# A change to a kernel

A Trainium2 kernel in Tile for eight cores. Each change is traced through the code before it is run; then its result is given, and at the end why.

## The inputs

From the reference program:

~~~python
D_MODEL = 1024
BATCH = 1
SEQ = 1024
DEPTH = 1
D_MIX = D_MODEL
GDN_HEADS = 4
GDN_HEAD_DIM = 128
GDN_WIDTH = GDN_HEADS * GDN_HEAD_DIM
POOL_WINDOWS = (2, 4, 8, 16)
POOL_GROUPS = len(POOL_WINDOWS)
POOL_WIDTH = D_MIX - GDN_WIDTH
POOL_GROUP_DIM = POOL_WIDTH // POOL_GROUPS
CONV_K = 4
CHUNK = 64
D_FF = ((8 * D_MODEL // 3 + 255) // 256) * 256
D_IN = 4 * GDN_WIDTH + 2 * GDN_HEADS + POOL_WIDTH
N_MOD = 9
EPS = 1e-6
kernel_name = "hybrid_gdn_pool_macaron_adaln"
_drawn_inputs = setup_float32
def setup_float32(seed: int = 0) -> dict:
    key = jax.random.key(0)
    ks = jax.random.split(key, 24)
    f32 = jnp.float32
    L, D = DEPTH, D_MODEL
    def nrm(k, shape, scale):
        return jax.random.normal(k, shape, f32) * scale
    def gain(k, shape):
        return 1.0 + 0.02 * jax.random.normal(k, shape, f32)
    dt = jnp.exp(jax.random.uniform(ks[11], (L, GDN_HEADS), f32, np.log(1e-3), np.log(1e-1)))
    return {
        "x": nrm(ks[0], (BATCH, SEQ, D), 1.0),
        "c": nrm(ks[1], (BATCH, D), 1.0),
        "w_ada": nrm(ks[2], (L, D, N_MOD * D), 0.5 * D ** -0.5),
        "b_ada": nrm(ks[3], (L, N_MOD * D), 0.01),
        "norm_ffn1": gain(ks[4], (L, D)),
        "ffn1_gate": nrm(ks[5], (L, D, D_FF), D ** -0.5),
        "ffn1_up": nrm(ks[6], (L, D, D_FF), D ** -0.5),
        "ffn1_down": nrm(ks[7], (L, D_FF, D), D_FF ** -0.5),
        "norm_mix": gain(ks[8], (L, D)),
        "w_in": nrm(ks[9], (L, D, D_IN), D ** -0.5),
        "conv_w": nrm(ks[10], (L, CONV_K, 3 * GDN_WIDTH), CONV_K ** -0.5),
        "a_log": jnp.log(jax.random.uniform(ks[12], (L, GDN_HEADS), f32, 1.0, 16.0)),
        "dt_bias": dt + jnp.log(-jnp.expm1(-dt)),
        "gdn_norm": gain(ks[13], (L, GDN_HEAD_DIM)),
        "pool_w": nrm(ks[14], (L, POOL_GROUPS, POOL_GROUP_DIM, POOL_GROUP_DIM), POOL_GROUP_DIM ** -0.5),
        "pool_scale": gain(ks[15], (L, POOL_WIDTH)),
        "w_out": nrm(ks[16], (L, D_MIX, D), D_MIX ** -0.5),
        "norm_ffn2": gain(ks[17], (L, D)),
        "ffn2_gate": nrm(ks[18], (L, D, D_FF), D ** -0.5),
        "ffn2_up": nrm(ks[19], (L, D, D_FF), D ** -0.5),
        "ffn2_down": nrm(ks[20], (L, D_FF, D), D_FF ** -0.5),
        "final_norm": gain(ks[21], (D,)),
    }
def setup_float32(seed=0):
    import zlib
    import numpy as np
    out = dict(_drawn_inputs(seed))
    spreads = {}
    factors = {'b_ada': 5.518,
     'norm_ffn1': 8.0,
     'norm_mix': 8.0,
     'a_log': 2.745,
     'gdn_norm': 38.744,
     'pool_scale': 28.714,
     'norm_ffn2': 40.699,
     'final_norm': 7.84}
    for name, (base, spread) in spreads.items():
        noise = np.random.default_rng([zlib.crc32(name.encode()), seed]).standard_normal(out[name].shape)
        drawn = base * np.exp(spread * noise) if base else spread * noise
        out[name] = __import__('jax').numpy.asarray(drawn.astype(out[name].dtype))
    for name, factor in factors.items():
        out[name] = (out[name] * factor).astype(out[name].dtype)
    return out
def setup_inputs():
    return {k: jnp.asarray(v).astype(jnp.bfloat16) for k, v in setup_float32(0).items()}
~~~

## The kernel

This version passes the check below. Parts that the changes do not touch are left out, as marked.

~~~python
import itertools
import math
import concourse.bass as bass
from concourse import mybir
from concourse.libnrt import PhysicalAddress, get_dma_mask_from_physical, logical_to_physical_core_id
BF = mybir.dt.bfloat16
F32 = mybir.dt.float32
I32 = mybir.dt.int32
AF = mybir.ActivationFunctionType
ALU = mybir.AluOpType
AX = mybir.AxisListType
GROUPS = [list(range(8))]
ALL = ("core_a", "core_b", "hbm")
EPS = 1e-6
HL = 16
TE = 128 + HL
OW = 1026
SENDS = ((0, 640), (640, 896), (896, OW))
COLS = [0, 320, 640, 896, 1024]
DIAGS = [t * 12 + b + h for b in (4, 8, 0) for h in range(4) for t in range(4)]
PRE = 132
KSTEPS = [[(3 * r + c, r) for r in range(7)] + ([(21, 7)] if c == 2 else []) for c in range(3)]
def input_shard_spec():
    return {"w_ada": (None, ALL, None), "c": (None, ALL)}
# ... lines 25 to 38 left out
def _body(tc, nc, pid, ins, outs, cp, bp, aw, ap, wp, op, pp, pq):
    def bank(name, dtype=F32):
        return pp.tile([128, 512 if dtype == F32 else 1024], dtype, tag="bank", name=name)
    def bank2(name, dtype=F32):
        return pq.tile([128, 512 if dtype == F32 else 1024], dtype, tag="bank2", name=name)
    def H(t, h):
        return t[:, h * 128:(h + 1) * 128]
    def pv(t, n):
        return t.rearrange("p (h t) -> p h t", h=n)
    def W(name, shape, dtype, offset):
        return aw.tile(shape, dtype, name=name, offset=offset)
    def P(name, shape, dtype, offset):
        return ap.tile(shape, dtype, name=name, offset=offset)
    def exchange(out, in_, **kw):
        with tc.collective(replica_groups=GROUPS, shared_outs=[out], sems=1) as cc:
            (recv,) = cc.sems
            inc = cc.remote_dma_broadcast_einops(out, in_, remote_sem=recv, **kw)
            cc.wait_inc(recv, inc, acquire=[out])
    def dep(later, earlier, sync=True):
        tc.add_manual_dep(later.ins, earlier.ins.name, mybir.DependencyInfo(
            mybir.DependencyClass.Sync if sync else mybir.DependencyClass.NoSync, mybir.DependencyReason.DATA), reason="order")
    tab = {"load": None, "users": []}
    def table(name):
        ld = nc.scalar.preload_act_table_set(name)
        for ins_ in tab["users"]:
            dep(ld, ins_, False)
        tab["load"], tab["users"] = ld, []
    def act_t(*a, **kw):
        ins_ = nc.scalar.activation(*a, **kw)
        dep(ins_, tab["load"], False)
        tab["users"].append(ins_)
        return ins_
    loads = []
    def load(out, in_, lag=3):
        ins_ = nc.sync.dma_start(out=out, in_=in_)
        if lag and len(loads) >= lag:
            dep(ins_, loads[-lag])
        loads.append(ins_)
        return ins_
    table("natural_log_exp_and_others")
    c_sb = cp.tile([128, 1], BF, name="c_sb")
    nc.sync.dma_start(out=c_sb[:], in_=ins["c"][:].rearrange("o p -> p o"))
    xt = bp.tile([128, 8 * OW], BF, name="xt", tag="xt")[:, 0:8192].rearrange("p (i d) -> p i d", d=1024)
# ... lines 82 to 87 left out
    rowa = cp.tile([128, 128], BF, name="rowa")
# ... lines 89 to 94 left out
    g1 = bp.tile([128, 8, 384], BF, name="g1", tag="gw")
    u1 = bp.tile([128, 8, 384], BF, name="u1", tag="uw")
# ... lines 97 to 99 left out
    rowb = cp.tile([32, 128], BF, name="rowb")
# ... lines 101 to 105 left out
    crow = cp.tile([48, 128], BF, name="crow")
# ... lines 107 to 113 left out
    alog = cp.tile([128, 4], BF, name="alog")
    nc.sync.dma_start(out=alog[:], in_=ins["a_log"][0].partition_broadcast(128))
    dtb = cp.tile([128, 4], BF, name="dtb")
# ... lines 117 to 119 left out
    wd1 = bp.tile([128, 22, 1024], BF, name="wd1", tag="wd")
# ... lines 121 to 123 left out
    pw = bp.tile([128, 4, 128], BF, name="pw")
    load(pw[:], ins["pool_w"][0].rearrange("g i o -> i g o"))
    fnb = bp.tile([128, 1024], BF, name="fnb")
    load(fnb[:], ins["final_norm"][:].partition_broadcast(128))
    wsrc = cp.tile([128, 256], BF, name="wsrc")
    nc.gpsimd.memset(wsrc[:], 0.0)
    identf = cp.tile([128, 128], F32, name="identf")
# ... lines 131 to 133 left out
    ident = cp.tile([128, 128], BF, name="ident")
# ... lines 135 to 137 left out
    epst = cp.tile([128, 1], F32, name="epst")
    nc.vector.memset(epst[:], EPS)
    qbias = cp.tile([128, 1], F32, name="qbias")
    nc.vector.memset(qbias[:], -0.5 * math.log(128.0))
    onec = cp.tile([128, 1], F32, name="onec")
    nc.vector.memset(onec[:], 1.0)
    ones = cp.tile([128, 128], BF, name="ones")
    nc.vector.memset(ones[:], 1.0)
    ce = cp.tile([128, 1], F32, name="ce")
# ... lines 147 to 150 left out
    cs = cp.tile([128, 1], BF, name="cs")
    nc.vector.tensor_tensor(cs[:], ce[:], c_sb[:], op=ALU.mult)
    modc = cp.tile([128, 72], F32, name="modc")
    vec = cp.tile([128, 101], F32, name="vec")
    def modpart(lo, hi, nm, wada, base):
        n = hi - lo
        ps = bank("ps_mod" + nm)
        for j in range(n):
            nc.tensor.matmul(ps[:, j:j + 1], lhsT=wada[:, (lo + j - base) * 128:(lo + j - base + 1) * 128], rhs=cs[:],
                             start=True, stop=True)
        part = cp.tile([128, n], F32, name="mpart" + nm)
        cpy = (nc.scalar.copy if lo == 0 else nc.vector.tensor_copy)(part[:], ps[:, 0:n])
        every = cp.tile([128, 8, n], F32, name="mevery" + nm)
        exchange(every[:], part[:], repeat="R p f -> S p R f")
        return every, cpy
    def modsum(lo, hi, every):
        i1 = nc.vector.tensor_reduce(modc[:, lo:hi], every[:].rearrange("p r f -> p f r"), axis=AX.X, op=ALU.add)
        i2 = nc.vector.tensor_tensor(modc[:, lo:hi], modc[:, lo:hi], vec[:, lo:hi], op=ALU.add)
        return i1, i2
    sc = cp.tile([128, 3, 8], F32, name="sc")
    def scales(i, m, v):
        return nc.vector.scalar_tensor_tensor(sc[:, i], modc[:, m * 8:m * 8 + 8], 1.0, vec[:, v:v + 8],
                                              op0=ALU.add, op1=ALU.mult)
    def warm(n, after=None, bk=None):
        ps = (bk or bank)("warm")
        mm = after
        for _ in range(n):
            m1 = nc.tensor.matmul(ps[:, 0:256], lhsT=ones[:], rhs=wsrc[:], start=True, stop=True)
            if mm is not None:
                dep(m1, mm, False)
            mm = m1
        return mm
    warm(22)
    everya, cpya = modpart(0, 16, "a", wadaA, 0)
    last = {}
    warm(6)
    for ld in early:
# ... lines 188 to 192 left out
    ss = cp.tile([128, 8], F32, name="ss")
    sh3 = cp.tile([128, 2, 2], F32, name="sh3")
    rs = cp.tile([128, 8], F32, name="rs")
    hT = P("hT", [128, 8, 1024], BF, 0)
    pgs1 = [None] * 3
    def order(*ins_):
        for a_, b_ in zip(ins_, ins_[1:]):
            dep(b_, a_, False)
    def rstd(gs):
        act_t(rs[:, gs], ss[:, gs], AF.Ln, scale=1.0 / 1024, bias=epst[:])
        last["rs"] = act_t(rs[:, gs], rs[:, gs], AF.Exp, scale=-0.5)
    def square_v(out, in_, acc):
        return nc.vector.scalar_tensor_tensor(out, in_, 1.0, in_, op0=ALU.mult, op1=ALU.mult, accum_out=acc)
    def scaled(eng, n, lo=0, hi=1024):
        return eng.tensor_scalar(xt[:, n, lo:hi], xt[:, n, lo:hi], rs[:, n:n + 1], 0.0, op0=ALU.mult, op1=ALU.add)
# ... lines 208 to 270 left out
    def gate_up(gt, ut, rhs, width, nm, place, recvs, pgs):
        hl = width - 128
        acts = [place("act%s%d" % (nm, c), [128, 8, width], BF, 16384 + c * 16 * width) for c in range(3)]
        def gate(c, hf):
            pgs[c] = bank("ps_g%d" % c)
            for k in range(8):
                nc.tensor.matmul(pgs[c][:], lhsT=gt[:, k, c * 128:(c + 1) * 128], rhs=rhs(k, hf),
                                 start=k == 0, stop=k == 7)
        def up(c, hf):
# ... lines 280 to 284 left out
            sg = wp.tile([128, 512], BF, name="sg")
# ... lines 286 to 317 left out
    nega = cp.tile([128, 4], F32, name="nega")
# ... lines 319 to 331 left out
    cw = cp.tile([128, 48], F32, name="cw")
# ... lines 333 to 337 left out
    tri = cp.tile([128, 128], BF, name="tri")
# ... lines 339 to 343 left out
    masknb = cp.tile([128, 128], BF, name="masknb")
    nc.gpsimd.tensor_copy(masknb[:], maskn[:])
    maskt = cp.tile([128, 128], F32, name="maskt")
# ... lines 347 to 358 left out
    lmask = cp.tile([128, 7, 128], BF, name="lmask")
# ... lines 360 to 362 left out
    flagt = cp.tile([128, 8], F32, name="flagt")
    nc.vector.memset(flagt[:, 0:1], 0.0)
    nc.vector.memset(flagt[:, 1:8], 1.0)
    flag = cp.tile([128, 1], F32, name="flag")
# ... lines 367 to 369 left out
    invc = cp.tile([128, 4, 128], F32, name="invc")
    flagn = cp.tile([128, 1], F32, name="flagn")
# ... lines 372 to 382 left out
    def load_win(*cols):
        for lo_, hi_ in cols:
            for k in (0, 4):
                load(win[:, k:k + 4, lo_:hi_], winv[:, k:k + 4, lo_:hi_])
    load_win((2048, 2304), (512, 768), (768, 1024), (1024, 1280), (1280, 1536))
    next(ffn1)
    xoT = op.tile([128, 8, TE], BF, name="xoT")
    hm = cp.tile([128, 2, 8], F32, name="hm")
# ... lines 391 to 394 left out
    dw = bp.tile([128, 8 * OW], BF, name="dw", tag="xt")
# ... lines 396 to 402 left out
    load_win((2304, 2568), (0, 256), (256, 512), (1536, 1792), (1792, 2048))
    for n, t in enumerate(DIAGS):
        (nc.vector if n % 4 == 0 else nc.gpsimd).tensor_scalar(diag[:, t], ident[:], cw[:, t:t + 1], 0.0, op0=ALU.mult, op1=ALU.add)
    for q in range(2):
        ps = bank2("ps_xo", BF)
        for k in range(4):
            nc.tensor.transpose(ps[:, k * 128:(k + 1) * 128], xo[:, (4 * q + k) * 128:(4 * q + k + 1) * 128], ident[:])
        nc.vector.tensor_copy(xoT[:, 4 * q:4 * q + 4, HL:TE], ps[:, 0:512].rearrange("p (k t) -> p k t", t=128))
    ps = bank2("ps_xh", BF)
    for k in range(8):
        nc.tensor.transpose(ps[:, k * HL:(k + 1) * HL], xh[:, k * 128:(k + 1) * 128], ident[0:HL, 0:HL])
# ... lines 414 to 416 left out
    JB = [(0, 3), (3, 6), (6, 8)]
    dps = [bank("ps_d%d" % b) for b in range(3)]
    for c in range(2):
        for n, (g, r) in enumerate(KSTEPS[c]):
            for b, (j0, j1) in enumerate(JB):
                for j in range(j0, j1):
                    nc.tensor.matmul(dps[b][:, (j - j0) * TE:(j - j0 + 1) * TE],
                                     lhsT=wd1[:, g, j * 128:(j + 1) * 128], rhs=rc1[c][:, r, :],
                                     start=(c == 0 and n == 0 and j == j0), stop=False)
    x1T = op.tile([128, 8, TE], F32, name="x1T")
    for b, (j0, j1) in enumerate(JB):
        for j in range(j0, j1):
            for n, (g, r) in enumerate(KSTEPS[2]):
                nc.tensor.matmul(dps[b][:, (j - j0) * TE:(j - j0 + 1) * TE],
                                 lhsT=wd1[:, g, j * 128:(j + 1) * 128], rhs=rc1[2][:, r, :],
                                 start=False, stop=(j == j1 - 1 and n == 7))
        for j in range(j0, j1):
            nc.vector.scalar_tensor_tensor(x1T[:, j], dps[b][:, (j - j0) * TE:(j - j0 + 1) * TE], hm[:, 0, j:j + 1],
                                           xoT[:, j], op0=ALU.mult, op1=ALU.add)
    everyc = cp.tile([128, 8, 32], F32, name="everyc")
    def late_mod(after):
        n = 32
        ps = bank2("ps_modc")
        for j in range(n):
            src = wadaB1[:, j * 128:(j + 1) * 128] if j < 16 else wadaB2[:, (j - 16) * 128:(j - 15) * 128]
            mm = nc.tensor.matmul(ps[:, j:j + 1], lhsT=src, rhs=cs[:], start=True, stop=True)
            dep(mm, after, False)
            after = mm
        partc = cp.tile([128, n], F32, name="partc")
        nc.vector.tensor_copy(partc[:], ps[:, 0:n])
        exchange(everyc[:], partc[:], repeat="R p f -> S p R f")
        return after
    def norm_T(xT, w, si, shift, out, nm):
        ps = bank("ps_n" + nm)
        pieces = JB if nm == "2" else [(0, 4), (6, 8), (4, 6)]
        for n, (j0, j1) in enumerate(pieces):
            sq = P("sqn3", [128, 256], BF, 37376) if nm == "3" and n == 2 else wp.tile([128, 512], BF, name="sqn")
            so, si_ = sq[:, 0:(j1 - j0) * w], xT[:, j0:j1].rearrange("p j t -> p (j t)")
            if nm == "3" and n == 2:
                nc.vector.tensor_tensor(so, si_, si_, op=ALU.mult)
            else:
                nc.scalar.activation(so, si_, AF.Square)
            for j in range(j0, j1):
                mm = nc.tensor.matmul(ps[:, 0:w], lhsT=ones[:], rhs=sq[:, (j - j0) * w:(j - j0 + 1) * w],
                                      start=(n == 0 and j == j0), stop=(n == len(pieces) - 1 and j == j1 - 1))
            if nm == "2" and j0 == 3:
                late_mod(mm)
        last["nm"] = mm
        warm(12, mm) if nm == "2" else warm(4, m8_part(mm))
        rstd = op.tile([128, TE], F32, name="rstd")
        act_t(rstd[:, 0:w], ps[:, 0:w], AF.Ln, scale=1.0 / 1024, bias=epst[:])
        act_t(rstd[:, 0:w], rstd[:, 0:w], AF.Exp, scale=-0.5)
        tmps, vecs = [], []
        for q in range(4):
            tmp = P("tmpn%d" % q, [128, 2, TE], BF, (20576 if nm == "2" else 32768) + 576 * q)
            tmps.append(tmp)
            vecs.append(nc.vector.tensor_tensor(tmp[:, :, 0:w], xT[:, 2 * q:2 * q + 2],
                                                rstd[:, 0:w].unsqueeze(1).to_broadcast([128, 2, w]), op=ALU.mult))
        for j in range(8):
            b_ = modc[:, shift * 8 + j:shift * 8 + j + 1]
            a_ = sc[:, si, j:j + 1]
            t_ = tmps[j // 2][:, j % 2, 0:w]
            if j in (0, 2, 4):
                last["na"] = nc.scalar.activation(out[:, j], t_, AF.Identity, bias=b_, scale=a_)
                tab["users"].append(last["na"])
            elif j in (1, 3):
                nc.gpsimd.tensor_scalar(out[:, j], t_, a_, b_, op0=ALU.mult, op1=ALU.add)
            else:
                last["nv"] = nc.vector.tensor_scalar(out[:, j], t_, a_, b_, op0=ALU.mult, op1=ALU.add)
                vecs.append(last["nv"])
        order(*vecs)
    h2T = op.tile([128, 8, TE], BF, name="h2T")
# ... lines 489 to 493 left out
    g2 = bp.tile([128, 8, 256], BF, name="g2", tag="gw")
    u2 = bp.tile([128, 8, 256], BF, name="u2", tag="uw")
    for m in range(8):
        load(wo[:, m], wov[:, m])
    for t_, v_ in ((g2, gv2), (u2, uv2)):
        for k in range(0, 8, 4):
            load(t_[:, k:k + 4], v_[:, k:k + 4, bass.ds(pid * 256, 256)])
    wdx = bp.tile([128, 22528], BF, name="wdx", tag="wd")
    gl = wdx[:, 0:6144].rearrange("p (k f) -> p k f", f=768)
    ul = wdx[:, 6144:12288].rearrange("p (k f) -> p k f", f=768)
    lul = []
    for t_, v_ in ((gl, gv2), (ul, uv2)):
        for k in range(8):
            lul.append(load(t_[:, k], v_[:, k, 2048:2816]))
    wda = wdx[:, 12288:22528].rearrange("p (g d) -> p g d", d=1024)
    wdv2 = ins["ffn2_down"][0].rearrange("(g p) d -> p g d", p=128)
    wrow = {}
    held = []
    for n, g in enumerate([16, 17, 18, 19, 20, 21, 0, 2, 4, 6]):
        wrow[g] = wda[:, n]
        held.append(load(wda[:, n], wdv2[:, g]))
    ps = bank2("ps_ba")
    for k in range(8):
        nc.tensor.matmul(ps[:, 0:8], lhsT=h2T[:, k, HL:TE], rhs=win[:, k, 2048:2056], start=k == 0, stop=k == 7)
    y = cp.tile([128, 8], F32, name="y")
    nc.vector.tensor_scalar(y[:, 0:4], ps[:, 0:4], -1.0, None, op0=ALU.mult)
    nc.vector.tensor_tensor(y[:, 4:8], ps[:, 4:8], dtb[:], op=ALU.add)
    ya = cp.tile([128, 8], F32, name="ya")
# ... lines 522 to 524 left out
    sp = cp.tile([128, 8], F32, name="sp")
    nc.vector.scalar_tensor_tensor(sp[:], y[:], 0.0, ya[:], op0=ALU.max, op1=ALU.add)
    gg = cp.tile([128, 4], F32, name="gg")
    nc.vector.tensor_tensor(gg[:], sp[:, 4:8], nega[:], op=ALU.mult)
    gh = cp.tile([128, 2, 4], BF, name="gh")
    nc.vector.tensor_copy(gh[:, 0], gg[:])
    nc.vector.tensor_tensor(gh[:, 1], gg[:], gh[:, 0], op=ALU.subtract)
    ghn = cp.tile([128, 2, 4], BF, name="ghn")
    nc.vector.tensor_scalar(ghn[:], gh[:], -1.0, None, op0=ALU.mult)
    table("exp_and_others")
    beta = cp.tile([128, 4], F32, name="beta")
    act_t(beta[:], sp[:, 0:4], AF.Exp, scale=-1.0)
    pre = P("pre", [128, 12, PRE], BF, 16384)
    def run(gen):
        for _ in gen:
            pass
    def project(ch, bk, ev=None):
        ps = bk("ps_pj%d" % ch)
        for m in range(2):
            for k in range(8):
                mm = nc.tensor.matmul(ps[:, m * PRE:(m + 1) * PRE], lhsT=win[:, k, (ch + m) * 128:(ch + m + 1) * 128],
                                 rhs=h2T[:, k, TE - PRE:TE], start=(m == 0 and k == 0), stop=(m == 1 and k == 7))
                if m * k < 7:
                    yield mm
        src = ps[:, 0:2 * PRE].rearrange("p (m t) -> p m t", t=PRE)
        i1 = nc.vector.tensor_scalar(pre[:, ch:ch + 2, 0:4], src[:, :, 0:4], flag[:], None, op0=ALU.mult)
        if ch >= 8:
            vq(i1)
        (ev or nc.scalar.copy)(pre[:, ch:ch + 2, 4:PRE], src[:, :, 4:PRE])
        yield mm
    conv_last = [None]
    def conv(ch, bk, dst, n):
        ps = bk("ps_cv%d" % ch)
        for h in range(n):
            for t in range(4):
                mm = nc.tensor.matmul(H(ps, h), lhsT=diag[:, t * 12 + ch + h], rhs=pre[:, ch + h, t + 1:t + 129],
                                      start=(h == 0 and t == 0), stop=(h == n - 1 and t == 3))
                if h < n - 1 or t < 3:
                    yield mm
        th = wp.tile([128, 512], F32, name="ri")
# ... lines 565 to 574 left out
    for p in range(2):
        run(conv(4 + 2 * p, bank, kS[:, p * 256:(p + 1) * 256], 2))
    ps = bank2("ps_gc")
    for n in range(2):
        nc.tensor.matmul(ps[:, 0:4], lhsT=tri[:], rhs=gh[:, n], start=n == 0, stop=n == 1)
    for n in range(2):
        nc.tensor.matmul(ps[:, 4:8], lhsT=ones[:], rhs=gh[:, n], start=n == 0, stop=n == 1)
    tt = cp.tile([128, 12], F32, name="tt")
    nc.vector.tensor_copy(tt[:, 0:8], ps[:, 0:8])
    nc.vector.tensor_tensor(tt[:, 8:12], tt[:, 4:8], tt[:, 0:4], op=ALU.subtract)
    et = cp.tile([128, 12], F32, name="et")
    bege = cp.tile([128, 4], F32, name="bege")
    decn = P("decn", [128, 512], BF, 21600)
    M = P("M", [128, 512], BF, 37376)
    Lm = P("Lm", [128, 6, 512], BF, 30208)
    L6 = P("L6", [128, 512], BF, 36352)
    def LV(b):
        return L6 if b == 6 else Lm[:, b]
    kd = P("kd", [128, 4, 128], BF, 38400)
    ruw = P("ruw", [128, 4, 256], BF, 39424)
    brk2 = cp.tile([128, 4], F32, name="brk2")
    rk2 = cp.tile([128, 4], F32, name="rk2")
    ssk = cp.tile([128, 4], F32, name="ssk")
# ... lines 598 to 600 left out
    for p in range(2):
# ... lines 602 to 610 left out
        sq = wp.tile([128, 256], BF, name="sqk")
# ... lines 612 to 624 left out
    etb = cp.tile([128, 4], BF, name="etb")
    def level(b, p, eng):
        return eng.tensor_tensor(pv(LV(b)[:, p * 256:(p + 1) * 256], 2), pv(M[:, p * 256:(p + 1) * 256], 2),
                                 lmask[:, b].unsqueeze(1).to_broadcast([128, 2, 128]), op=ALU.mult)
    vchain = [None]
    def vq(ins_):
        if vchain[0] is not None:
            dep(ins_, vchain[0], False)
        vchain[0] = ins_
        return ins_
    def invert_ssk(p):
        h2 = slice(2 * p, 2 * p + 2)
        dep(vq(nc.vector.tensor_scalar(ssk[:, h2], psG[p][:, 256:258], 4.0 * EPS, None, op0=ALU.add)), actd[p])
        vq(nc.vector.reciprocal(rk2[:, h2], ssk[:, h2]))
        vq(nc.vector.tensor_tensor(brk2[:, h2], rk2[:, h2], beta[:, h2], op=ALU.mult))
    def matrix(p):
        for m in range(2):
            h = 2 * p + m
            vq(nc.vector.scalar_tensor_tensor(H(M, h), H(psG[p], m), brk2[:, h:h + 1], H(decn, h), op0=ALU.mult, op1=ALU.mult))
    psl = [None, None]
    def first(p):
        vq(level(0, p, nc.vector))
        psl[p] = bank("ps_L0", BF)
        for m in range(2):
            nc.tensor.transpose(H(psl[p], m), H(Lm[:, 0], 2 * p + m), ident[:])
    def start_dt(p):
        DT[p] = wp.tile([128, 256], BF, name="DT%d" % p)
        return vq(nc.vector.tensor_tensor(pv(DT[p][:], 2), idb, pv(psl[p][:, 0:256], 2), op=ALU.subtract))
    def start_dn(p):
        Dn[p] = wp.tile([128, 256], BF, name="Dn%d" % p)
        return vq(nc.vector.tensor_tensor(pv(Dn[p][:], 2), idb, pv(Lm[:, 0, p * 256:(p + 1) * 256], 2), op=ALU.subtract))
# ... lines 656 to 676 left out
    later = []
    def flush(n, after):
        for o_, i_, s_ in later[:n]:
            dep(nc.vector.tensor_scalar(o_, i_, s_, None, op0=ALU.mult), after, False)
        del later[:n]
# ... lines 682 to 684 left out
        ps = bank2("ps_kn", BF)
# ... lines 686 to 694 left out
    rka = cp.tile([128, 4], F32, name="rka")
    def g_values():
        rkb = cp.tile([128, 4], F32, name="rkb")
# ... lines 698 to 703 left out
        ps = bank2("ps_vn", BF)
# ... lines 705 to 713 left out
    def g_last():
        ps = bank2("ps_L6", BF)
        for h in range(4):
            mm = nc.tensor.transpose(H(ps, h), H(L6, h), ident[:])
            if h < 3:
                yield mm
        nc.vector.tensor_scalar(L6T[0:64, :].rearrange("p (h t) -> p h t", t=128)[:, :, 64:128],
                                ps[0:64, 0:512].rearrange("p (h t) -> p h t", t=128)[:, :, 64:128], -1.0, None, op0=ALU.mult)
        yield mm
# ... lines 723 to 727 left out
    def g_pool(q):
        ps = bank2("ps_p")
# ... lines 730 to 739 left out
        yield mm
    def pool_sums(q, after, sync=False):
        g0 = 2 * q
        i1 = nc.gpsimd.tensor_scalar(pT[:, g0:g0 + 2, 0:HL], pT[:, g0:g0 + 2, 0:HL], flag[:], 0.0, op0=ALU.mult, op1=ALU.add)
# ... lines 744 to 763 left out
    def g_decay():
        ps = bank2("ps_dT", BF)
        for h in range(4):
            mm = nc.tensor.transpose(H(ps, h), H(decn, h), ident[:])
            if h < 3:
                yield mm
        nc.vector.tensor_tensor(pv(dect[:], 4), pv(ps[:, 0:512], 4), ident[:].unsqueeze(1).to_broadcast([128, 4, 128]), op=ALU.add)
        yield mm
    cdi = P("cdi", [128, 4, 128], BF, 23648)
    for h in range(4):
        i1 = nc.gpsimd.tensor_scalar(cdi[:, h], ident[:], et[:, 4 + h:5 + h], 0.0, op0=ALU.mult, op1=ALU.add)
        dep(i1, lastl, False)
    def side():
        yield from g_keys()
        for p in range(2):
            yield from conv(8 + 2 * p, bank2, vS[:, p * 256:(p + 1) * 256], 2)
        yield from g_pool(0)
        yield from g_last()
        yield from g_values()
        yield from g_pool(1)
        yield from project(0, bank2)
        yield from project(2, bank2)
    fill = side()
    chain = [None]
    def seq(mm):
        if chain[0] is not None:
            dep(mm, chain[0], False)
        chain[0] = mm
    def pump(n):
        for _ in range(n):
            mm = next(fill, None)
            if mm is not None:
                seq(mm)
    u = op.tile([128, 4, 128], BF, name="u")
    wn = op.tile([128, 4, 128], BF, name="wn")
    send1 = op.tile([128, 8, 192], BF, name="send1")
    s1v = send1[:].rearrange("p (h t) c -> p h t c", t=2)
    YG = op.tile([128, 2, 512], BF, name="YG")
    V = P("V", [128, 4, 128], BF, 33280)
    evac = (nc.scalar.copy, nc.vector.tensor_copy)
    def y_step(b):
# ... lines 805 to 811 left out
        for p in range(2):
            Y = wp.tile([128, 256], BF, name="Y%d" % p)
# ... lines 814 to 816 left out
    def half(t, b, odd):
        return t.rearrange("p (n two s) -> p n two s", two=2, s=1 << b)[:, :, odd, :]
    def packed(t, b):
        return t.rearrange("p (n s) -> p n s", s=1 << b)
    def dt_step(pd, p, m, Y, b, start, stop):
        o_ = packed(pd[:, m * 64:(m + 1) * 64], b)
        if p == 1:
            seq(nc.tensor.matmul(o_, lhsT=ident[:], rhs=half(H(DT[p], m), b, 1), start=start, stop=False))
        seq(nc.tensor.matmul(o_, lhsT=H(Dn[p], m), rhs=half(H(Y, m), b, 1), start=start and p == 0, stop=stop))
    def dt_new(pd, p, b):
        new = half(DT[p][:], b, 1)
        if p == 0:
            return nc.vector.tensor_tensor(new, packed(pd[:, 0:128], b), new, op=ALU.add)
        return nc.scalar.copy(new, packed(pd[:, 0:128], b))
# ... lines 831 to 856 left out
        ps = bank("ps_YG")
# ... lines 858 to 864 left out
        ps = bank("ps_V")
# ... lines 866 to 904 left out
    for mm in g_decay():
        seq(mm)
    mix = op.tile([128, 8, 128], BF, name="mix")
    gcol = cp.tile([128, 1], F32, name="gcol")
    nc.vector.tensor_scalar(gcol[:], vec[:, 100:101], 0.5, None, op0=ALU.mult)
    wps = []
    WB = [(0, 4), (4, 6), (6, 8)]
    def w_part(ms, b, after=None):
        for m in ms:
            for d in range(*WB[b]):
                mm = nc.tensor.matmul(H(wps[b], d - WB[b][0]), lhsT=wo[:, m, d * 128:(d + 1) * 128], rhs=mix[:, m],
                                      start=(d == WB[b][0] and m == 4), stop=(d == WB[b][1] - 1 and m == 3))
                if after is not None:
                    dep(mm, after, False)
                    after = mm
        return mm
# ... lines 921 to 924 left out
    def z_part(m, after, k0, n=4):
        for k in range(k0, k0 + n):
            mm = nc.tensor.matmul(H(pz, m), lhsT=win[:, k, 1536 + m * 128:1536 + (m + 1) * 128],
                                  rhs=h2T[:, k, HL:TE], start=(m == 0 and k == 0), stop=(m == 3 and k == 7))
            dep(mm, after, False)
            after = mm
        if m == 3 and k0 == 4:
            th = wp.tile([128, 512], F32, name="ri")
            act_t(th[:], pz[:], AF.Tanh, scale=0.5)
            last["zg"] = nc.vector.scalar_tensor_tensor(zg[:], th[:], 1.0, pz[:], op0=ALU.add, op1=ALU.mult)
        return after
    def q_part(after, n):
        for h in range(4):
            if n == 0:
                mm = nc.tensor.matmul(H(psq, h), lhsT=ident[:], rhs=H(qdT, h), start=h == 0, stop=False)
            else:
                mm = nc.tensor.matmul(H(psq, h), lhsT=wn[:, h], rhs=H(inT, h), start=False, stop=h == 3)
            dep(mm, after, False)
            after = mm
        if n == 1:
            last["qp"] = nc.vector.tensor_copy(qp[:], psq[:])
        return after
    def pool_part(after):
        ps = bank("ps_pw")
        for g in range(4):
            mm = nc.tensor.matmul(H(ps, g), lhsT=pw[:, g], rhs=pld[:, g], start=g == 0, stop=g == 3)
            dep(mm, after, False)
            after = mm
        for g in range(4):
            i1 = nc.vector.tensor_scalar(mix[:, 4 + g], H(ps, g), vec[:, 96 + g:97 + g], None, op0=ALU.mult)
            dep(i1, last["qp"], False)
            last["qp"] = i1
        return after
    S = P("S", [128, 8, 64], BF, 30208)
# ... lines 959 to 963 left out
    def RT(c):
        return recv1[:, c, 0:128]
    def RB(c):
        return recv1[:, c, 128:192]
    def apply(out, lt, rhs, add, start=True, stop=True):
        seq(nc.tensor.matmul(out, lhsT=ident[:], rhs=add, start=start, stop=False))
        seq(nc.tensor.matmul(out, lhsT=lt, rhs=rhs, start=False, stop=stop))
    def zf(m, k0):
        chain[0] = z_part(m, chain[0], k0)
    qconv = itertools.chain(*[conv(2 * p, bank2, qS[:, p * 256:(p + 1) * 256], 2) for p in range(2)])
    def qf(n):
        for _ in range(n):
            mm = next(qconv, None)
            if mm is not None:
                seq(mm)
# ... lines 979 to 981 left out
    for ld in lul[10:13]:
# ... lines 983 to 985 left out
    ps = bank("ps_S")
# ... lines 987 to 989 left out
    ps = bank("ps_S")
    apply(ps[:, 0:64], RT(2), S[:, 2], RB(2))
    nc.vector.tensor_copy(S[:, 3], ps[:, 0:64])
    ps = bank("ps_C")
    seq(nc.tensor.matmul(ps[:, 128:256], lhsT=RT(5), rhs=A4[:], start=True, stop=False))
    seq(nc.tensor.matmul(ps[:, 0:128], lhsT=A4[:], rhs=RT(5), start=False, stop=False))
    apply(ps[:, 256:320], RT(5), RB(4), RB(5), start=False)
    nc.scalar.copy(c45[:], ps[:, 0:320])
    qf(5)
    q0 = conv_last[0]
    ps = bank("ps_S")
    apply(ps[:, 0:64], RT(3), S[:, 3], RB(3))
    dep(q0, nc.vector.tensor_copy(S[:, 4], ps[:, 0:64]), False)
    ps = bank("ps_C")
    seq(nc.tensor.matmul(ps[:, 0:128], lhsT=c45[:, 128:256], rhs=RT(6), start=True, stop=False))
    apply(ps[:, 128:192], RT(6), c45[:, 256:320], RB(6), start=False)
    nc.scalar.copy(c456[:], ps[:, 0:192])
    qf(5)
    ps = bank("ps_S")
# ... lines 1009 to 1014 left out
        seq(nc.tensor.matmul(H(pe, h), lhsT=etb[:, h:h + 1].to_broadcast([128, 128]), rhs=ident[:], start=h == 0, stop=h == 3))
# ... lines 1016 to 1021 left out
    sqq = P("sqq", [128, 512], BF, 20576)
    pkq = bank2("ps_KQ")
    for h in range(4):
        seq(nc.tensor.matmul(H(pkq, h), lhsT=H(kS, h), rhs=H(qS, h), start=h == 0, stop=h == 3))
    dep(nc.vector.tensor_tensor(inT[:], pkq[:], dect[:], op=ALU.mult), lastS, False)
    nc.scalar.activation(sqq[:], qS[:], AF.Square, scale=0.128)
    for p in range(2):
        h2 = slice(2 * p, 2 * p + 2)
        pu, pw2 = bank("ps_u1"), bank("ps_w1")
        for m in range(2):
            seq(nc.tensor.matmul(H(pw2, m), lhsT=H(DT[p], m), rhs=ruw[:, 2 * p + m, 128:256], start=m == 0, stop=m == 1))
        for m in range(2):
            seq(nc.tensor.matmul(H(pu, m), lhsT=H(DT[p], m), rhs=ruw[:, 2 * p + m, 0:128], start=m == 0, stop=m == 1))
        (nc.vector.tensor_copy if p == 0 else nc.scalar.copy)(wn[:, h2], pv(pw2[:, 0:256], 2))
        dep(nc.scalar.copy(u[:, h2], pv(pu[:, 0:256], 2)), last["act"], False)
    for m in (1, 2):
        zf(m, 0)
# ... lines 1039 to 1049 left out
    epsq = cp.tile([128, 1], F32, name="epsq")
    nc.vector.memset(epsq[:], 512.0 * EPS * EPS)
    og = wp.tile([128, 512], F32, name="ri")
# ... lines 1053 to 1057 left out
    for p in range(2):
# ... lines 1059 to 1063 left out
        if p == 0:
            for ld in lul[14:16] + held[0:1]:
                dep(ld, mm)
        sq[p] = wp.tile([128, 256], BF, name="sqk")
        act_t(sq[p][:], pso[p][:, 0:256], AF.Square)
    wps.extend([bank2("ps_w%d" % b) for b in range(3)])
    chain[0] = w_part((4, 5, 6, 7), 0, chain[0])
    for p in range(2):
        pp_ = slice(p * 256, (p + 1) * 256)
        ps = bank("ps_on")
        seq(nc.tensor.matmul(ps[:, 0:256], lhsT=ones[:], rhs=sqq[:, pp_], start=True, stop=False))
        seq(nc.tensor.matmul(ps[:, 0:256], lhsT=ones[:], rhs=sq[p][:], start=False, stop=True))
        ro = P("ro%d" % p, [128, 256], F32, 39424 + 1024 * p)
        i1 = act_t(ro[:], ps[:, 0:256], AF.Ln, scale=1.0 / 128, bias=epsq[:])
        if p:
            dep(i1, lastro, False)
        lastro = act_t(ro[:], ro[:], AF.Exp, scale=-0.5)
        lastog = nc.vector.scalar_tensor_tensor(og[:, pp_], pso[p][:, 0:256], gcol[:], zg[:, pp_], op0=ALU.mult, op1=ALU.mult)
        lastmix[p] = nc.vector.tensor_tensor(mix[:, 2 * p:2 * p + 2].rearrange("p h t -> p (h t)"), og[:, pp_], ro[:], op=ALU.mult)
    m1, m2 = modsum(40, 72, everyc)
    order(lastog, m1, lastmix[0], m2, scales(2, 7, 88), lastmix[1])
    nc.vector.tensor_scalar(hm[:, 1], modc[:, 64:72], 0.5, None, op0=ALU.mult)
    m8d = P("m8d", [128, 8, 128], BF, 26624)
    for k in range(8):
        nc.gpsimd.tensor_scalar(m8d[:, k], ident[:], hm[:, 1, k:k + 1], 0.0, op0=ALU.mult, op1=ALU.add)
    m8b = P("m8b", [128, 1024], F32, 28672)
    def m8_part(after):
        banks = []
        for q in range(2):
            ps = bank("ps_m8")
            mm = nc.tensor.matmul(ps[:], lhsT=ones[:], rhs=m8d[:, 4 * q:4 * q + 4].rearrange("p k t -> p (k t)"),
                                  start=True, stop=True)
            dep(mm, after, False)
            after = mm
            banks.append(ps)
        last["m8"] = banks
        return after
    oall = bp.tile([128, 8 * OW], BF, name="oall", tag="xt")[:].rearrange("p (r d) -> p r d", d=OW)
    hall = [W("hall%d" % q, [128, 8, 512], BF, 8192 * q) for q in range(2)]
    cm = tc.collective(replica_groups=GROUPS, shared_outs=[hall[0][:], hall[1][:]], sems=2)
    cc = cm.__enter__()
    mm = chain[0]
    for b in (1, 2):
        mm = w_part((4, 5, 6, 7), b, mm)
    for b in range(3):
        mm = w_part((0, 1), b, mm)
    x2T = P("x2T", [128, 8, 128], F32, 16384)
    for b in (2, 0, 1):
        mm = w_part((2, 3), b, mm)
        for d in range(*WB[b]):
            po = H(wps[b], d - WB[b][0])
            if b == 2:
                t_ = P("x2s%d" % d, [128, 128], F32, 20480 + 512 * d)
                nc.scalar.activation(t_[:], po, AF.Identity, scale=modc[:, 40 + d:41 + d])
                nc.gpsimd.tensor_tensor(x2T[:, d], t_[:], x1T[:, d, HL:TE], op=ALU.add)
            else:
                nc.vector.scalar_tensor_tensor(x2T[:, d], po, modc[:, 40 + d:41 + d], x1T[:, d, HL:TE],
                                               op0=ALU.mult, op1=ALU.add)
    warm(5, mm)
    h3 = P("h3", [128, 8, 128], BF, 20480)
    norm_T(x2T, 128, 2, 6, h3, "3")
    for q in range(2):
        dep(nc.vector.tensor_copy(m8b[:, q * 512:(q + 1) * 512], last["m8"][q][:]), last["nv"], False)
    x2n = P("x2n", [128, 1024], F32, 22528)
    for q in range(2):
        ps = bank("ps_x2")
        for k in range(4):
            mm = nc.tensor.transpose(H(ps, k), x2T[:, 4 * q + k], identf[:])
            dep(mm, last["nm"], False)
        dep(nc.scalar.copy(x2n[:, q * 512:(q + 1) * 512], ps[:]), last["na"], False)
    hinc = [cc.remote_dma_broadcast_einops(hall[q][:], h3[:, 4 * q:4 * q + 4].rearrange("p k t -> p (k t)"),
                                           remote_sem=cc.sems[q], repeat="R p f -> S p R f") for q in range(2)]
    for q in range(2):
        cc.wait_inc(cc.sems[q], hinc[q], acquire=[hall[q][:]])
    cm.__exit__(None, None, None)
    table("silu_and_others")
    actl = P("actl", [128, 6, 128], BF, 40960)
    lps = {}
    nmm = 0
    for nm, wt, bk in (("g", gl, bank), ("u", ul, bank2)):
        for b, n in ((0, 4), (1, 2)):
            ps = lps[nm, b] = bk("ps_l" + nm)
            for m in range(n):
                for k in range(8):
                    i_ = 4 * b + m
                    mm = nc.tensor.matmul(H(ps, m), lhsT=wt[:, k, i_ * 128:(i_ + 1) * 128], rhs=h3[:, k],
                                          start=(m == 0 and k == 0), stop=(m == n - 1 and k == 7))
                    nmm += 1
                    if nmm == 48:
                        gatemm = mm
    for b, n in ((0, 4), (1, 2)):
        sg = wp.tile([128, 512], BF, name="sg")
        act_t(sg[:, 0:n * 128], lps["g", b][:, 0:n * 128], AF.Silu)
        nc.vector.tensor_tensor(actl[:, 4 * b:4 * b + n].rearrange("p m t -> p (m t)"), sg[:, 0:n * 128],
                                lps["u", b][:, 0:n * 128], op=ALU.mult)
    wdb = W("wdb", [128, 12, 1024], BF, 16384)
    for n, g in enumerate([8, 10, 12, 14, 1, 3, 5, 7, 9, 11, 13, 15]):
        wrow[g] = wdb[:, n]
        ld = load(wdb[:, n], wdv2[:, g])
        if n < 3:
            dep(ld, gatemm)
    hv = [h_[:].rearrange("p r (k t) -> p r k t", t=128) for h_ in hall]
    dep(nc.gpsimd.memset(oall.rearrange("p r d -> p (r d)").bitcast(F32), 0.0), gatemm)
    act2 = [P("act2%d" % c, [128, 8, 128], BF, 32768 + 2048 * c) for c in range(2)]
    rc2 = [P("rc2%d" % c, [128, 8, 128], BF, 36864 + 2048 * c) for c in range(2)]
    cm = tc.collective(replica_groups=GROUPS, shared_outs=[rc2[0][:], rc2[1][:], oall], sems=3)
    cc = cm.__enter__()
    sems = cc.sems
    incs = []
    for c in range(2):
        for hf in range(2):
            pg, pu = bank("ps_g"), bank2("ps_u")
            for ps, wt in ((pg, g2), (pu, u2)):
                for k in range(8):
                    nc.tensor.matmul(ps[:], lhsT=wt[:, k, c * 128:(c + 1) * 128], rhs=hv[k // 4][:, 4 * hf:4 * hf + 4, k % 4, :],
                                     start=k == 0, stop=k == 7)
            sg = wp.tile([128, 512], BF, name="sg")
            act_t(sg[:], pg[:], AF.Silu)
            nc.vector.tensor_tensor(act2[c][:, 4 * hf:4 * hf + 4].rearrange("p s t -> p (s t)"), sg[:], pu[:], op=ALU.mult)
        incs.append(cc.remote_dma_broadcast_einops(rc2[c][:], act2[c][:], remote_sem=sems[c], rearrange="R p S f -> S p R f"))
    for c in range(2):
        cc.wait_inc(sems[c], incs[c], acquire=[rc2[c][:]])
    table("natural_log_exp_and_others")
    def route(arm, src, dst):
        base = arm.logical - arm.logical % 8
        a, b = (logical_to_physical_core_id(base + r, arm.node_id_4) for r in (src, dst))
        return PhysicalAddress.from_phys(b, node_id=arm.node_id_4), get_dma_mask_from_physical(a, b)
    yps = [bank("ps_y%d" % q) for q in range(4)]
    s2 = cp.tile([128, 5], F32, name="s2")
    part = s2[:, 4:5]
    x3 = P("x3", [128, 1024], F32, 8192)
    x3g = P("x3g", [128, OW], BF, 12288)
    st0 = [(actl[:, i_], 16 + i_) for i_ in range(6)] + [(rc2[0][:, r], 2 * r) for r in range(8)]
    st1 = [(rc2[1][:, r], 2 * r + 1) for r in range(8)]
    prev = None
    for q, a in ((0, 0), (1, 0), (0, 1), (1, 1), (2, 0), (2, 1), (3, 0), (3, 1)):
# ... lines 1200 to 1202 left out
        st = (st0, st1)[a]
        for n, (lt, g) in enumerate(st):
            mm = nc.tensor.matmul(yq, lhsT=lt, rhs=wrow[g][:, qs], start=(a == 0 and n == 0), stop=(a == 1 and n == 7))
            if n == 0 and prev is not None:
                dep(mm, prev, False)
        prev = mm
# ... lines 1209 to 1211 left out
        if q == 3:
            vecs.append(nc.vector.tensor_reduce(part, s2[:, 0:3], axis=AX.X, op=ALU.add))
        vecs.append(nc.vector.tensor_tensor(x3[:, qs], x3[:, qs], x2n[:, qs], op=ALU.add))
        if q == 3:
            vecs.append(nc.vector.tensor_scalar(part, part, 1.0 / 1024, EPS, op0=ALU.mult, op1=ALU.add))
        order(*vecs)
        junk = bank2("junk2")
        nc.scalar.activation(junk[:, 0:wq], x3[:, qs], AF.Square, accum_out=s2[:, q:q + 1])
        nc.vector.tensor_tensor(x3g[:, qs], x3[:, qs], fnb[:, qs], op=ALU.mult)
# ... lines 1221 to 1223 left out
    for arm in tc.SwitchCoreId([mybir.EngineType.Pool]):
        me = arm.logical % 8
        if me:
            to, mask = route(arm, me, 0)
            for lo, hi in SENDS:
                cc.remote_dma(oall[:, me, lo:hi].bitcast(F32), x3g[:, lo:hi].bitcast(F32), remote_sem=sems[2],
                              pid=to.pnc, routing_id=to.rid, dma_engine_mask=mask)
        else:
            total = len(SENDS) * sum(bin(route(arm, r, 0)[1]).count("1") for r in range(1, 8))
            cc.wait_inc(sems[2], total, acquire=[oall])
# ... lines 1234 to 1238 left out
    for r in range(1, 8):
        for lo, hi in ((0, 256), (256, 1024)) if r == 1 else ((0, 1024),):
            nc.vector.tensor_scalar(fo[:, r, lo:hi], oall[:, r, lo:hi], oall[:, r, 1024:OW].bitcast(F32), None, op0=ALU.mult)
            (nc.scalar if lo else nc.sync).dma_start(out=ov[:, r, lo:hi], in_=fo[:, r, lo:hi])
~~~

## The check

Each version is built for the chip and then run in the instruction-level simulator with its race detector on. The run must end, and the outputs must be finite and agree with the reference within bounds. A version can fail by a data race, a semaphore race, a deadlock, NaN or inf, wrong values, a read of memory that it has not written, or a refusal by the build. The simulator fills memory that was never written with NaN and refuses most reads of bytes that still belong to an earlier tile. Tile gives a tile its slot at its first write; tiles of one tag take their slots in the order in which the code first writes them, while other ready work may be reordered; a deadlock over slots is found when the kernel is built.

## Change 1, to the kernel above

~~~diff
--- before.py
+++ after.py
@@ -459,10 +459,12 @@
             for j in range(j0, j1):
                 mm = nc.tensor.matmul(ps[:, 0:w], lhsT=ones[:], rhs=sq[:, (j - j0) * w:(j - j0 + 1) * w],
                                       start=(n == 0 and j == j0), stop=(n == len(pieces) - 1 and j == j1 - 1))
+                if nm == "3" and j == 0:
+                    x2_part(0, mm)
             if nm == "2" and j0 == 3:
                 late_mod(mm)
         last["nm"] = mm
-        warm(12, mm) if nm == "2" else warm(4, m8_part(mm))
+        warm(12, mm) if nm == "2" else warm(3, m8_part(x2_part(1, mm, True)))
         rstd = op.tile([128, TE], F32, name="rstd")
         act_t(rstd[:, 0:w], ps[:, 0:w], AF.Ln, scale=1.0 / 1024, bias=epst[:])
         act_t(rstd[:, 0:w], rstd[:, 0:w], AF.Exp, scale=-0.5)
@@ -1097,6 +1099,7 @@
             after = mm
             banks.append(ps)
         last["m8"] = banks
+        last["m8mm"] = after
         return after
     oall = bp.tile([128, 8 * OW], BF, name="oall", tag="xt")[:].rearrange("p (r d) -> p r d", d=OW)
     hall = [W("hall%d" % q, [128, 8, 512], BF, 8192 * q) for q in range(2)]
@@ -1121,16 +1124,25 @@
                                                op0=ALU.mult, op1=ALU.add)
     warm(5, mm)
     h3 = P("h3", [128, 8, 128], BF, 20480)
+    x2n = P("x2n", [128, 1024], F32, 22528)
+    x2cp = []
+    def x2_part(q, anchor, after=False):
+        ps = bank("ps_x2")
+        prev_ = anchor if after else None
+        for k in range(4):
+            mm_ = nc.tensor.transpose(H(ps, k), x2T[:, 4 * q + k], identf[:])
+            if prev_ is not None:
+                dep(mm_, prev_, False)
+            prev_ = mm_
+        if not after:
+            dep(anchor, prev_, False)
+        x2cp.append(nc.scalar.copy(x2n[:, q * 512:(q + 1) * 512], ps[:]))
+        return prev_
     norm_T(x2T, 128, 2, 6, h3, "3")
+    for i1 in x2cp:
+        dep(i1, last["na"], False)
     for q in range(2):
         dep(nc.vector.tensor_copy(m8b[:, q * 512:(q + 1) * 512], last["m8"][q][:]), last["nv"], False)
-    x2n = P("x2n", [128, 1024], F32, 22528)
-    for q in range(2):
-        ps = bank("ps_x2")
-        for k in range(4):
-            mm = nc.tensor.transpose(H(ps, k), x2T[:, 4 * q + k], identf[:])
-            dep(mm, last["nm"], False)
-        dep(nc.scalar.copy(x2n[:, q * 512:(q + 1) * 512], ps[:]), last["na"], False)
     hinc = [cc.remote_dma_broadcast_einops(hall[q][:], h3[:, 4 * q:4 * q + 4].rearrange("p k t -> p (k t)"),
                                            remote_sem=cc.sems[q], repeat="R p f -> S p R f") for q in range(2)]
     for q in range(2):
@@ -1139,23 +1151,27 @@
     table("silu_and_others")
     actl = P("actl", [128, 6, 128], BF, 40960)
     lps = {}
-    nmm = 0
-    for nm, wt, bk in (("g", gl, bank), ("u", ul, bank2)):
-        for b, n in ((0, 4), (1, 2)):
-            ps = lps[nm, b] = bk("ps_l" + nm)
-            for m in range(n):
-                for k in range(8):
-                    i_ = 4 * b + m
-                    mm = nc.tensor.matmul(H(ps, m), lhsT=wt[:, k, i_ * 128:(i_ + 1) * 128], rhs=h3[:, k],
-                                          start=(m == 0 and k == 0), stop=(m == n - 1 and k == 7))
-                    nmm += 1
-                    if nmm == 48:
-                        gatemm = mm
+    local = [(nm, wt, b, m) for b, n in ((0, 4), (1, 2)) for nm, wt in (("g", gl), ("u", ul)) for m in range(n)]
+    for nm, bk in (("g", bank), ("u", bank2)):
+        for b in range(2):
+            lps[nm, b] = bk("ps_l" + nm)
+    mm = last["m8mm"]
+    for n, k in enumerate((0, 2, 4, 5, 1, 6, 7, 3)):
+        for nm, wt, b, m in local:
+            i_ = 4 * b + m
+            m1 = nc.tensor.matmul(H(lps[nm, b], m), lhsT=wt[:, k, i_ * 128:(i_ + 1) * 128], rhs=h3[:, k],
+                                  start=(m == 0 and n == 0), stop=(m == (3, 1)[b] and n == 7))
+            dep(m1, mm, False)
+            mm = m1
+        if n == 3:
+            gatemm = mm
     for b, n in ((0, 4), (1, 2)):
         sg = wp.tile([128, 512], BF, name="sg")
         act_t(sg[:, 0:n * 128], lps["g", b][:, 0:n * 128], AF.Silu)
         nc.vector.tensor_tensor(actl[:, 4 * b:4 * b + n].rearrange("p m t -> p (m t)"), sg[:, 0:n * 128],
                                 lps["u", b][:, 0:n * 128], op=ALU.mult)
+    for ld in held[8:10]:
+        dep(ld, gatemm)
     wdb = W("wdb", [128, 12, 1024], BF, 16384)
     for n, g in enumerate([8, 10, 12, 14, 1, 3, 5, 7, 9, 11, 13, 15]):
         wrow[g] = wdb[:, n]
@@ -1173,8 +1189,8 @@
     for c in range(2):
         for hf in range(2):
             pg, pu = bank("ps_g"), bank2("ps_u")
-            for ps, wt in ((pg, g2), (pu, u2)):
-                for k in range(8):
+            for k0, ps, wt in ((0, pg, g2), (0, pu, u2), (4, pg, g2), (4, pu, u2)):
+                for k in range(k0, k0 + 4):
                     nc.tensor.matmul(ps[:], lhsT=wt[:, k, c * 128:(c + 1) * 128], rhs=hv[k // 4][:, 4 * hf:4 * hf + 4, k % 4, :],
                                      start=k == 0, stop=k == 7)
             sg = wp.tile([128, 512], BF, name="sg")
~~~

### Trace

1. The diff, hunk by hunk.
 - `norm_T`: after the j = 0 matmul of the "3" call, `x2_part(0, mm)` is called. The tail becomes `warm(3, m8_part(x2_part(1, mm, True)))`. Tag "bank".
 - `m8_part` stores `last["m8mm"]`.
 - `x2n` and `x2_part` move ahead of `norm_T(x2T, ...)`. The copies are collected in `x2cp` and tied to `last["na"]` afterwards; the old loop goes.
 - Local gate/up matmuls become k-outer over four banks (two "bank", two "bank2"), chained from `last["m8mm"]`; `gatemm` is set at n == 3.
 - `held[8:10]` gain a dependency on `gatemm`.
 - Sharded gate/up alternates `pg` and `pu` in groups of four k.

2. Names. `x2_part` is a local of `_body`, used inside `norm_T` only when nm == "3". That call comes after the `def`, and the "2" call takes `warm(12, mm)`. `x2T`, `identf` and `x2cp` are all bound by then. `last["m8mm"]` is written inside `norm_T` "3" and read later. `i_` and `bk` are bound. Nothing is undefined.

3. Operands of the moved transposes: `nc.tensor.transpose(H(ps, k), x2T[:, 4 * q + k], identf[:])` takes fp32 [128, 128] from SBUF into fp32 PSUM columns of one 2 KiB bank, as before. `x2T` is written by the vector and gpsimd instructions ahead of `norm_T`, and Tile tracks those reads. Four transposes times 512 bytes fill 2048 bytes exactly.

4. Does `x2n` in its new place overlap anything live? It holds 22528 to 26624. `h3` is 20480 to 22528, `m8d` 26624 to 28672, `tmpn` starts at 32768 and `sqn3` at 37376. The `x2s6` and `x2s7` tiles (23552 to 24576) are read by the gpsimd adds that produce `x2T[:, 6:8]`. The first x2n copy waits, through `last["na"]`, for the whole norm, which sums the squares of those same columns. That data chain closes the reuse.

5. The first hooked matmul. For nm "3", `pieces` is `[(0, 4), (6, 8), (4, 6)]`. On the first trip n = 0, j0 = 0, j = 0, so `start=(n == 0 and j == j0)` is True. This matmul is thus the first write of `ps = bank("ps_n3")`. Immediately after it the code calls `x2_part(0, mm)` with `after=False`.

6. Inside that call: `ps = bank("ps_x2")`, `prev_ = None`, then k = 0, 1, 2, 3 transposes write this second tile of tag "bank", with no dependency among themselves. Then `if not after: dep(anchor, prev_, False)`. In `dep(later, earlier)`, later is the anchor, so the norm's first matmul must follow transpose k = 3. Could an edge from an already traced instruction to a later traced one be legal in itself? The printed code uses such edges, for instance `for ld in lul[14:16] + held[0:1]: dep(ld, mm)`, so the backward direction alone is not the issue; what matters is which tiles are first written at each end.

7. Both ends involve first writes of one tag.
 - In code order, tag "bank" is first written by the matmul at j = 0 (`ps_n3`) and next by transpose k = 0 (`ps_x2`).
 - Tile keeps the first writes of one tag in that code order, so transpose k = 0 must wait until the j = 0 matmul has been placed and `ps_n3` has its slot.
 - The new edge makes the j = 0 matmul wait for transpose k = 3. That transpose lands in the same `ps_x2` tile, whose slot comes with the tile's first write; no transpose can be placed while `ps_x2` is queued behind `ps_n3`.
 Thus `ps_n3` waits for `ps_x2` and `ps_x2` waits for `ps_n3`. The number of slots does not enter: an idle bank does not change which tile is next in the tag's order. Calling `bank("ps_n3")` earlier does not help either, because the slot is given at the first write, and that is exactly the anchored matmul.

8. Is there an earlier write that would have opened `ps_n3`? In `norm_T` the bank is created, then squares go to `sqn`, and the matmul on `ps[:, 0:w]` is the first instruction to touch it. No memset or warm matmul writes it; `warm(5, mm)` has its own tile. The cycle stays closed.

9. The second call, `x2_part(1, mm, True)`, sets `prev_ = anchor`, so its transposes come after the last norm matmul, in agreement with code order. `m8_part` then follows transpose 3 and `warm(3, ...)` follows `m8_part`. The bank order n3, x2, x2, m8, m8, warm is freed by `Ln`, by the copies after `last["na"]` and by the `m8b` copies after `last["nv"]`, none of which waits for a later matmul. Only the first call is at odds.

10. Local matmuls. k runs 0, 2, 4, 5, 1, 6, 7, 3, all eight once. At n = 0 the order is g0 m = 0..3, u0 m = 0..3, g1 m = 0, 1, u1 m = 0, 1. Each bank's m = 0 matmul has `start`. The Trainium skill's PSUM page says `first_mm` clears the bits of the whole bank over the written quadrants, so m = 1..3 overwrite on their first trip and add afterwards; the chain keeps m = 0 first. Final stops fall at m = 3 or m = 1 with n = 7. Values are right.

11. `held[8:10]` are the loads of rows g = 4 and 6. `gatemm` at n == 3 needs `gl`, `ul` and `h3`, loaded or made without those rows, and the later `wdb` loads lag behind them. No cycle arises. The sharded loop visits k 0..3 then 4..7 per bank, with start at 0 and stop at 7 intact.

12. Weighing. Values, operands, offsets and the DMA gates hold up. The fault is `dep(anchor, prev_, False)` in steps 5 to 8: a cycle between the first writes of two tiles of tag "bank", present on every schedule and met while the kernel is being built. The forecast is a deadlock over slots.

Verdict before the run: it deadlocks (chance of passing: 9 in 100).

### Result

The version deadlocked.

~~~text
concourse.bass_interp.DeadlockException: Deadlock detected!
Core 0, ins I-1100, InstDMACopy from kernel.py::73 deadlocked waiting for instruction I-2125, InstMatmult from kernel.py::1162 to complete in instruction I-1100
Core 0, ins I-1101, InstDMACopy from kernel.py::73 deadlocked waiting for instruction I-2125, InstMatmult from kernel.py::1162 to complete in instruction I-1101
Core 0, ins I-2015, InstMatmult from kernel.py::460 deadlocked waiting for instruction I-2020, InstMatmult from kernel.py::1133 to start in instruction I-2015
Core 0, ins I-2017, InstMatmult from kernel.py::1133 deadlocked waiting for instruction I-2015, InstMatmult from kernel.py::460 to start in instruction I-2017
Core 0, ins I-2018, InstMatmult from kernel.py::1133 deadlocked waiting for instruction I-2015, InstMatmult from kernel.py::460 to start in instruction I-2018
Core 0, ins I-2018, InstMatmult from kernel.py::1133 deadlocked waiting for instruction I-2017, InstMatmult from kernel.py::1133 to start in instruction I-2018
Core 0, ins I-2019, InstMatmult from kernel.py::1133 deadlocked waiting for instruction I-2017, InstMatmult from kernel.py::1133 to start in instruction I-2019
Core 0, ins I-2020, InstMatmult from kernel.py::1133 deadlocked waiting for instruction I-2019, InstMatmult from
~~~

## Trying a fix

Step 7 found it: I-2015 (line 460) is the first norm matmul, waiting for transpose I-2020; I-2017 (line 1133) waits back. I-1100 and I-1101 (line 73) only await gate matmul I-2125. The message is cut. Open `ps_x2` before `ps_n3`, keeping the edge.

~~~diff
--- before.py
+++ after.py
@@ -458,12 +458,14 @@
                 nc.scalar.activation(so, si_, AF.Square)
             for j in range(j0, j1):
+                if nm == "3" and j == 0:
+                    x2mm = x2_part(0)
                 mm = nc.tensor.matmul(ps[:, 0:w], lhsT=ones[:], rhs=sq[:, (j - j0) * w:(j - j0 + 1) * w],
                                       start=(n == 0 and j == j0), stop=(n == len(pieces) - 1 and j == j1 - 1))
                 if nm == "3" and j == 0:
-                    x2_part(0, mm)
+                    dep(mm, x2mm, False)
             if nm == "2" and j0 == 3:
                 late_mod(mm)
         last["nm"] = mm
-        warm(12, mm) if nm == "2" else warm(3, m8_part(x2_part(1, mm, True)))
+        warm(12, mm) if nm == "2" else warm(3, m8_part(x2_part(1, mm)))
         rstd = op.tile([128, TE], F32, name="rstd")
         act_t(rstd[:, 0:w], ps[:, 0:w], AF.Ln, scale=1.0 / 1024, bias=epst[:])
@@ -1127,7 +1129,6 @@
     x2n = P("x2n", [128, 1024], F32, 22528)
     x2cp = []
-    def x2_part(q, anchor, after=False):
+    def x2_part(q, prev_=None):
         ps = bank("ps_x2")
-        prev_ = anchor if after else None
         for k in range(4):
             mm_ = nc.tensor.transpose(H(ps, k), x2T[:, 4 * q + k], identf[:])
@@ -1135,6 +1136,4 @@
                 dep(mm_, prev_, False)
             prev_ = mm_
-        if not after:
-            dep(anchor, prev_, False)
         x2cp.append(nc.scalar.copy(x2n[:, q * 512:(q + 1) * 512], ps[:]))
         return prev_
~~~

The transposes now open their bank before the norm matmul opens its own, so tag order and the kept edge agree. Values stay the same. Both `ps_x2` banks remain held until the copies after `last["na"]`; with four slots the second `ps_m8` waits only for `Ln`, which needs no later matmul. The remaining risks are a fault hidden behind this one, in the gated `held[8:10]` loads or the new matmul order, and the slot count, which is left out. Chance of passing: 84 in 100.

The patched version passed the check.

The run confirms that opening `ps_x2` before `ps_n3` ends the deadlock, and that the bank count suffices in this order; the patched version was not run on a chip. The patch cures the fault for the check. It keeps the edge from the last transpose to the norm's first matmul and gives up no part of the change. The gates on `held[8:10]` and the new matmul orders passed with it, but were not tested alone.

## Why change 1 failed

The rule that decides the case is the one stated with the check: tiles of one tag are first written in the order in which the code writes them. An added edge between the first writes of two such tiles has to point the same way. Before the change it did: the transposes were traced after `norm_T`, and `dep(mm, last["nm"], False)` made them follow the norm's last matmul, so `ps_n3` was open long before `ps_x2`.

On a chip. The build stops while the instructions are being ordered, so no program exists and nothing reaches a chip.

The trace in hindsight. Step 6 is false in one clause: it says that the transposes of the first call have no dependency among themselves. `prev_` is None only at k = 0; `prev_ = mm_` then sets it, so `dep(mm_, prev_, False)` chains k = 1, 2 and 3 each to the one before. The verdict does not rest on that clause, because the chain only adds a second path from the fourth transpose back to the first. Steps 5, 7 and 8 decided it, and they hold, as does the edge that step 6 names. Recounted: 12 matmuls per k, so `gatemm` is the 48th; `held[8:10]` holds rows 4 and 6; `x2s6` and `x2s7` span 23552 to 24576. As to step 9's claim that the banks are freed in time, the pool size is not printed, but `dps` keeps three tiles of that tag open at once in the version that passes. The patched version, with `ps_x2` ahead of `ps_n3`, agrees with it but does not test the order that step 9 lists. Steps 10 and 11 are supported by the patched version, which keeps those lines. The failing version itself was not run past the build.

To carry over. When a helper that opens a pool tile is called after a first write to another tile of the same tag, check that no added edge makes the earlier traced first write wait for the later tile's instructions. To place the later work first, trace it first.
